# A change to a kernel

A Trainium2 kernel in raw Bass. Each change is traced through the code before it is run; then its result is given, and at the end why.

## The inputs

From the reference program:

~~~python
D_MODEL = 1024
BATCH = 1
SEQ = 256
DEPTH = 2
D_FF = 2816
N_EVEN = (DEPTH + 1) // 2
N_ODD = DEPTH // 2
N_ADA = 9
EPS = 1e-6
NEG_INF = -1e30
Q_BLOCK = 128
CONV_WIDTH = 512
CONV_GROUPS = 8
CONV_TAPS = 3
MLA_HEADS = 8
MLA_NOPE = 64
MLA_ROPE = 32
MLA_V = 64
Q_LORA = 256
KV_LORA = 128
ROPE_THETA = 10000.0
HY_IN = 3 * CONV_WIDTH + Q_LORA + KV_LORA + MLA_ROPE
HY_MIX = CONV_WIDTH + MLA_HEADS * MLA_V
NSA_HEADS = 16
NSA_KV_HEADS = 2
NSA_GROUP = NSA_HEADS // NSA_KV_HEADS
NSA_DK = 64
CMP_BLOCK = 32
CMP_STRIDE = 16
CMP_HID = 128
SLC_BLOCK = 64
N_SEL = 8
WINDOW = 512
FORCE_SCORE = 1e4
NSA_KV_W = 2 * NSA_KV_HEADS * NSA_DK
NSA_IN = NSA_HEADS * NSA_DK + 3 * NSA_KV_W + 3 * NSA_HEADS
N_MIXERS = 2
CONV_WIDTH_2 = 31
N_HEADS = 8
HEAD_DIM = 64
QK_WIDTH = N_HEADS * 2 * HEAD_DIM
V_WIDTH = N_HEADS * 2 * HEAD_DIM
RMS_EPS = 1e-6
SUBLN_EPS = 1e-5
LN_EPS = 1e-5
N_CONV_LAYERS = (DEPTH + 1) // 2
N_ATTN_LAYERS = DEPTH // 2
_drawn_inputs = setup_inputs
def setup_inputs(seed=0):
    out = dict(first_inputs(seed))
    for name, value in second_inputs(seed + 1).items():
        if name != "x":
            out[name + "_2"] = value
    return out
def setup_inputs(seed=0):
    import zlib
    import numpy as np
    out = dict(_drawn_inputs(seed))
    spreads = {}
    factors = {'norm_g': 3.615,
     'hy_q_norm': 8.0,
     'hy_kv_norm': 8.0,
     'nsa_cmp_pe': 21.264,
     'nsa_gate_b': 23.262,
     'attn_lambda_q1_2': 6.694,
     'attn_lambda_q2_2': 3.944,
     'conv_b_pw1_2': 2.667,
     'conv_ln_b_2': 2.809}
    for name, (base, spread) in spreads.items():
        noise = np.random.default_rng([zlib.crc32(name.encode()), seed]).standard_normal(out[name].shape)
        drawn = base * np.exp(spread * noise) if base else spread * noise
        out[name] = __import__('jax').numpy.asarray(drawn.astype(out[name].dtype))
    for name, factor in factors.items():
        out[name] = (out[name] * factor).astype(out[name].dtype)
    return out
~~~

## The kernel

This version passes the check below. Parts that the changes do not touch are left out, as marked.

~~~python
import math
from contextlib import ExitStack
from itertools import groupby
import numpy as np
import concourse.bass as bass
from concourse import mybir
F32 = mybir.dt.float32
F32R = mybir.dt.float32r
BF16 = mybir.dt.bfloat16
I32 = mybir.dt.int32
ALU = mybir.AluOpType
ACT = mybir.ActivationFunctionType
AXX = mybir.AxisListType.X
P = 128
T = 256
TT = T // P
D = 1024
KD = D // P
# ... lines 19 to 21 left out
SLAB = 2048
EPS = 1e-6
DVE_TAPS = 20
NADA = 9
PAIR = 4
# ... lines 27 to 36 left out
    at = 0
# ... lines 38 to 49 left out
NCMP = (T - 32) // 16 + 1
# ... lines 51 to 65 left out
class Count(dict):
    def take(self, name, n=1):
        v = self.get(name, 0)
        self[name] = v + n
        return v
def program(nc, x_in, pos_in, vec_in, con_in, ada_in, stream_in, out):
    ctx = ExitStack()
    with ctx:
# ... lines 74 to 79 left out
        raw = [sb(f"raw{s}", [P, SLAB]) for s in range(3)]
        hi = [sb(f"hi{s}", [P, SLAB], F32R) for s in range(3)]
        lo = [sb(f"lo{s}", [P, SLAB], F32R) for s in range(3)]
        ada_raw = sb("ada_raw", [P, 2, 2 * SLAB])
        ada_acc = sb("ada_acc", [P, PAIR * P])
        x = sb("x", [P, KD, T])
        hf = sb("hf", [P, KD, T])
# ... lines 87 to 89 left out
        gf = sb("gf", [P, 2 * T])
# ... lines 91 to 100 left out
        mod = sb("mod", [P, 2 * NADA * KD])
        gain = sb("gain", [P, KD])
# ... lines 103 to 108 left out
        one = sb("one", [P, 2])
# ... lines 110 to 132 left out
        AB = ps("AB", [P, 2, 512])
        M = ps("M", [P, 512])
        N = ps("N", [P, 512])
# ... lines 136 to 143 left out
        ada_in_ = [sem(f"ada_in{s}") for s in range(3)]
        ada_mac = sem("ada_mac")
        ada_cols = sem("ada_cols")
        ada_first = sem("ada_first")
        ada_part = sem("ada_part")
        ada_late = [sem(f"ada_late{s}") for s in range(2)]
        ada_mod = sem("ada_mod")
# ... lines 151 to 158 left out
        rstd_ready = sem("rstd_ready")
        u_ready = sem("u_ready")
# ... lines 161 to 223 left out
        def v(name, i=0, n=1, rows=slice(None)):
            at = VEC[name][0] + i
            return vec[rows, at:at + n]
        def modv(layer, j, k=0, n=1):
            at = (layer * NADA + j) * KD + k
            return mod[:, at:at + n]
# ... lines 230 to 247 left out
        NSLAB = sum({"ffn": 3 * NSTEP, "hybrid": 14, "nsa": 16, "conformer": 12, "diff": 16}.get(kind, 0)
# ... lines 249 to 261 left out
        WIDE = P
        def ada_chunks(buf):
            if buf < 2:
                w = ada_raw[:, buf, :].rearrange("p (k n) -> p k n", k=KD)
                return [w[:, k, :] for k in range(KD)]
# ... lines 267 to 273 stand in the diff
        DIFF_SLABS = [4 * part + j for j in range(4) for part in range(3)] + [12, 13, 14, 15]
        def score_bank(g, lead):
            b = g % (lead + 1)
            return Y[:, 2 * b:2 * b + 2, :].rearrange("p k t -> p (k t)") if b < 2 else AB[:, 0, :]
        def turn_bank(G):
            return Y[:, 4 + 2 * (G % 2):6 + 2 * (G % 2), :].rearrange("p k t -> p (k t)")
        def out_bank(bt):
            return M if bt % 2 == 0 else N
# ... lines 282 to 285 left out
        blocks = [hf[:, 2 * kv:2 * kv + 2, :].rearrange("p k t -> p (k t)")[:, 0:32 * NCMP] for kv in range(2)]
        kcz = small[:, 8:8 + 4 * NCMP].rearrange("p (m n) -> p m n", m=2)
        vblk = [hf[0:4 * NCMP, 6 + g, :] for g in range(2)]
# ... lines 289 to 294 left out
        diag += [ada_raw[:, 1, i * SLAB:(i + 1) * SLAB].rearrange("p (n m) -> p n m", m=P) for i in range(2)]
# ... lines 296 to 351 left out
        def y_bank(b):
            return Y[:, 2 * b:2 * b + 2, :].rearrange("p k t -> p (k t)")
# ... lines 354 to 357 left out
        ab_tok = by_token(AB[:, :, :])
        def tok(t_):
            return t_[:, :].rearrange("p (t n) -> p t n", t=TT)
        def result_bank(eng, c, n, b):
            last = c["slab"] - c["ahead"] - 1
# ... lines 363 to 370 left out
        def _(sp):
            c = Count()
            def load(slot, slab, n):
                if not isinstance(n, int) or n:
                    sp.wait_ge(lo_done[slot], n)
                sp.dma_start(raw[slot][:, :], stream_in[bass.ds(slab, 1), :, :].rearrange("a p n -> (a p) n")
                             ).then_inc(raw_in[slot], 16)
            def next_slab():
                j = c.take("slab")
                load(j % 3, j, j // 3)
            def load_unit(slot, first, part, n):
                if not isinstance(n, int) or n:
                    sp.wait_ge(lo_done[slot], n)
                sp.dma_start(raw[slot][:, :].rearrange("p (s n) -> p s n", s=2),
                             stream_in[bass.ds(first, 2), :, part * SLAB // 2:(part + 1) * SLAB // 2].rearrange(
                                 "s p n -> p s n")).then_inc(raw_in[slot], 16)
            def next_unit(part):
                j = c.take("slab")
                load_unit(j % 3, j - part, part, j // 3)
            def load_ada(buf, q, done):
                if done is not None:
                    sp.wait_ge(ada_mac, done)
                sp.dma_start(ada_raw[:, buf, :], ada_in[bass.ds(q, 1), :, :].rearrange("a p n -> (a p) n")
                             ).then_inc(ada_in_[buf], 16)
            def begin():
                sp.dma_start(vec[:, :], vec_in).then_inc(vec_loaded, 16)
# ... lines 397 to 407 stand in the diff
                    sp.dma_start(ada_raw[:, 0, half], ada_in[3, :, half]).then_inc(ada_late[n], 16)
                next_unit(1)
                sp.dma_start(qT[:, 0, :].bitcast(I32), pos_in.partition_broadcast(P)).then_inc(pos_loaded, 16)
            def ffn(f):
                q0, n_ada = ADA_FFN.get(f, (0, 0))
# ... lines 413 to 416 left out
                if f == 0:
                    sp.wait_ge(ada_first, ADA_BEGIN)
                j0 = c.take("slab", 3 * NSTEP - 3) - 1
                (sa, na), (sb_, nb), (sw, nw) = step_slots(j0)
                def step(i, ada, a):
                    load_unit(sb_, i * 3 + (j0 - 3), 1, i + nb)
                    load(sw, i * 3 + (j0 - 1), i + nw)
                    if ada:
                        load_ada(0, i + (q0 - 1), i * KD + KD * (q0 - 1 - ADA_PE))
                    if a:
                        load_unit(sa, i * 3 + j0, 0, i + (na + 1))
                for flags, run in groupby(range(1, NSTEP), lambda i: (i <= n_ada, i < NSTEP - 1)):
                    run = list(run)
                    with sp.Fori(run[0], run[-1] + 1) as i:
# ... lines 431 to 438 left out
            def hybrid():
# ... lines 440 to 445 left out
                load_ada(0, ADA_MIX[0], KD * (ADA_MIX[0] - ADA_PE))
                some(HY_SLABS[3:9])
                load_ada(0, ADA_MIX[1], KD * (ADA_MIX[1] - ADA_PE))
                some(HY_SLABS[9:14])
            def end():
                for k in range(0, KD, 2):
                    sp.wait_ge(x_new, c["x_new"] - KD + k + 2)
                    sp.dma_start(out[:, k:k + 2, :], x[:, k:k + 2, :]).then_inc(stored, 16)
                sp.wait_ge(stored, 16 * KD // 2)
# ... lines 455 to 461 left out
        def _(pe):
# ... lines 463 to 467 left out
            def cols(q):
                pe.wait_ge(ada_mac, q * KD + KD * (1 - ADA_PE))
                for j in range(PAIR):
                    mm = nc.tensor.matmul(M[:, j * WIDE:(j + 1) * WIDE], ada_acc[:, j * P:(j + 1) * P],
                                          one[:, 0:1].to_broadcast([P, WIDE]), start=True, stop=True)
                mm.then_inc(ada_cols, 1)
            def keep_warm(n):
                for _ in range(n):
                    nc.tensor.matmul(AB[:, 1, :], zero_b[:, 0:P], zero_b[:, :], start=True, stop=True)
            def begin():
                def acc_cols(q, n, acc):
                    pe.wait_ge(ada_mac, n * KD)
                    for j in range(PAIR):
                        mm = nc.tensor.matmul(first_bank(q)[:, j * WIDE:(j + 1) * WIDE], acc[:, j * P:(j + 1) * P],
                                              one[:, 0:1].to_broadcast([P, WIDE]), start=True, stop=True)
                    mm.then_inc(ada_first, 1)
                def matvec(q, buf):
                    w = ada_chunks(buf)
                    for j in range(PAIR):
                        for k in range(KD):
                            mm = nc.tensor.matmul(first_bank(q)[:, j * WIDE:(j + 1) * WIDE],
                                                  w[k][:, j * P:(j + 1) * P], cact[:, k:k + 1].to_broadcast([P, WIDE]),
                                                  start=(k == 0), stop=(k == KD - 1))
                    mm.then_inc(ada_first, 1)
                pe.wait_ge(const_ready, 1)
                pe.wait_ge(act_ready, 1)
# ... lines 494 to 504 stand in the diff
                    for k in range(KD // 2):
# ... lines 506 to 512 stand in the diff
                                          one[:, 0:1].to_broadcast([P, WIDE]), start=False, stop=True,
                                          skip_group_check=True)
                mm.then_inc(ada_first, 1)
            def sums(parts, ones_):
                for i, (done, n, sq) in enumerate(parts):
                    pe.wait_ge(done, n)
                    for t in range(TT):
                        mm = nc.tensor.matmul(M[:, t * WIDE:(t + 1) * WIDE], sq[:, t * P:(t + 1) * P], ones_[:, 0:WIDE],
# ... lines 521 to 523 left out
            def spread(fill=None):
                if fill:
                    keep_warm(fill[0])
                pe.wait_ge(root_ready, TT * c.take("stat") + TT)
                for t in range(TT):
                    mm = nc.tensor.matmul(N[:, t * P:(t + 1) * P], root[:, t:t + 1].to_broadcast([P, P]),
                                          ident[:, :], start=True, stop=True)
                mm.then_inc(rstd_ready, 1)
                if fill:
                    keep_warm(fill[1])
            def stat(n_chunks, ones_, base=0):
                s0 = c.take("sq", n_chunks)
                sums([(sq_ready, s0 + k + 1, hf[:, base + k, :]) for k in range(n_chunks)], ones_)
                spread()
            def tree_sums(sq):
                s0, p0 = c.take("sq", KD), c.take("pair", 3)
                sums([(sq_ready, s0 + 5, sq[:, 4, :]), (sq_ready, s0 + 6, sq[:, 5, :]),
                      (pair_ready, p0 + 3, sq[:, 0, :]), (sq_ready, s0 + 7, sq[:, 6, :]),
                      (sq_ready, s0 + 8, sq[:, 7, :])], ones[1024])
            def stat_tree(sq):
                tree_sums(sq)
                spread(fill=(4, 5))
            def norm(n):
                if n in DEFERRED:
                    c.take("sq", KD)
                elif n >= 6:
                    stat(KD, ones[1024])
                elif n:
                    stat_tree(hf)
# ... lines 553 to 561 left out
                return nc.tensor.matmul(out_, h_lo[:, k, at], w_hi, start=False, stop=stop)
            def up(slot, part):
                w_hi, w_lo = unit(slot)
                for t in range(TT):
                    for kk in range(KD // 2):
# ... lines 567 to 576 stand in the diff
                        k = part * KD // 2 + kk
                        if k:
                            wait_h(k)
                            for t in range(TT):
                                mm = mm3_tok(y_tok[:, t], k, t, w_hi[:, kk], w_lo[:, kk], False, k == KD - 1)
                            continue
                        pe.wait_ge(hh_ready, c["h"] - KD + 1)
                        for t in range(TT):
                            for w in (w_hi, w_lo):
                                nc.tensor.matmul(y_tok[:, t], h_hi[:, 0, t * P:(t + 1) * P], w[:, 0], start=w is w_hi,
                                                 stop=False)
                        wait_h(0)
                        for t in range(TT):
                            nc.tensor.matmul(y_tok[:, t], h_lo[:, 0, t * P:(t + 1) * P], w_hi[:, 0], start=False,
                                             stop=False)
                    mm.then_inc(used[j % 3], 1)
            def turn_gated(done):
                pe.wait_ge(gf_done, done)
                for t in range(TT):
                    for cc in range(2):
                        mm = nc.tensor.transpose(N[:, cc * T + t * P:cc * T + (t + 1) * P],
                                                 gf[:, t * T + cc * P:t * T + (cc + 1) * P], ident[:, :])
# ... lines 599 to 628 left out
            def down(slot, t_hi=g_hi, t_lo=g_lo, first=False, last=False, between=None):
                for n in range(KD):
                    if n == KD // 2 and between:
                        between()
# ... lines 633 to 635 left out
                                 t_hi[:, cc * T:(cc + 1) * T], t_lo[:, cc * T:(cc + 1) * T],
                                 first and n % 2 == 0 and cc == 0, False, skip_group_check=True)
                    if last and n % 2 and n < KD - 1:
                        mm.then_inc(y_ready, 1)
                mm.then_inc(used[slot], 1)
# ... lines 641 to 647 stand in the diff
                ring = step_slots(c.take("slab", 3 * NSTEP - 3))
                def step(i, ada, first=False, last=False):
                    pe.wait_ge(lo_done[ring[0][0]], i + (ring[0][1] + 1))
                    up(ring[0][0], 0)
                    if first:
# ... lines 653 to 661 left out
                    down(ring[2][0], first=first, between=behind if last else None)
# ... lines 663 to 677 left out
            def final():
                stat_tree(hf)
            READERS = {"a": read_act, "d": read_dve, "c": cu_done, "y": yc_done, "h": hid_ready, "m": cmp_copied,
                       "g": gate_in, "e": lam_exp}
            def result(*readers):
# ... lines 683 to 688 left out
                return AB[:, o % 2, :]
# ... lines 690 to 716 left out
            def out_product_of(h0):
                parts_of = {}
                def part(j, chunks):
# ... lines 720 to 730 left out
                return part
# ... lines 732 to 741 left out
            def attention(groups, lead, beside=None):
                g0 = c.take("grp", len(groups))
                b0 = c.take("batch", groups[-1]["batch"] + 1)
                def scores(g):
# ... lines 746 to 750 left out
                    if "mask" in gr:
                        bank = score_bank(g, lead)
                        w = gr["room"] if not gr.get("flat") else 2 * gr["room"]
# ... lines 754 to 757 left out
                        n, r = gr.get("heads", len(gr["units"])), r_ap.shape[-1]
                        out_ = bank[:, 0:n * gr["room"]].rearrange("p (u r) -> p u r", u=n)[:, :, m_at:m_at + r]
                        nc.tensor.matmul(out_, l_ap, r_ap.unsqueeze(1).to_broadcast([P, n, r]), start=False, stop=True,
# ... lines 761 to 769 left out
                def transposes(g):
# ... lines 771 to 777 left out
                    if gr.get("flat"):
# ... lines 779 to 782 left out
                    for u in range(gr.get("maps", len(gr["units"]))):
# ... lines 784 to 816 left out
            def hybrid():
# ... lines 818 to 829 left out
                features(halves(y_bank(0)))
                s0 = c.take("sq", 3)
                for k in range(3):
                    pe.wait_ge(sq_ready, s0 + k + 1)
                    for t in range(TT):
                        at = (k // 2 * TT + t) * WIDE
                        mm = nc.tensor.matmul(M[:, at:at + WIDE], hf[:, k, t * P:(t + 1) * P],
                                              ones[(256, 256, 128)[k]][:, 0:WIDE], start=(k == 0 and t == 0), stop=(k > 0),
                                              skip_group_check=True)
                mm.then_inc(stat_ready, 2)
                half(0, y_bank(1))
                pe.wait_ge(root_ready, TT * c.take("stat", 2) + 2 * TT)
                for i in range(2 * TT):
                    mm = nc.tensor.matmul(N[:, i * P:(i + 1) * P], root4[:, i:i + 1].to_broadcast([P, P]), ident[:, :],
                                          start=True, stop=True)
                mm.then_inc(rstd_ready, 2)
# ... lines 846 to 882 left out
                pe.wait_ge(ada_mod, ADA_MIX[0] + 1)
# ... lines 884 to 929 left out
            def nsa():
# ... lines 931 to 996 left out
                for g in range(2):
                    mm = nc.tensor.matmul(N[0:4 * NCMP, P + g * 64:P + (g + 1) * 64], hid4[:, g, :],
# ... lines 999 to 1005 left out
                def only(reader):
                    pe.wait_ge(*single[-1])
                    single.append(reader)
                    return AB[:, 1, :]
                def query_part(j, part):
                    if part == 0:
                        held["w"], held["outs"] = slab(), halves(only((read_act, c.take("read_a") + 1)))
                        keys_read["q", j] = c["read_a"]
                    parts(held["w"], held["outs"], (2 * part, 2 * part + 1))
# ... lines 1015 to 1023 left out
                beside = {8 * (j - 1) + s_: (lambda j=j, some=some: [query_part(j, part) for part in some])
                          for j in range(1, 4) for s_, some in enumerate(((0,), (1,), (2,), (3,), (4,), (5, 6), (7,)))}
                part = out_product_of(c["h"])
                beside.update({25: lambda: turn_pair(0), 27: lambda: turn_pair(1), 30: lambda: turn_pair(2),
                               34: lambda: part(0, range(0, 2))})
                attention(nsa_groups(), LEAD["nsa"], beside)
                part(0, range(2, 6))
                turn_pair(3)
                part(1, range(0, 6))
                for j in range(2):
                    part(j, range(6, KD))
# ... lines 1035 to 1037 left out
            def conformer():
# ... lines 1039 to 1052 left out
                for k in range(KD):
                    pe.wait_ge(dw_done, k + 1)
                    mm = nc.tensor.matmul(N[:, 0:T], ones[1024][:, :], qT[:, k, :], start=(k == 0), stop=(k == KD - 1))
                mm.then_inc(mean_ready, 1)
                s0 = c.take("sq", KD)
                sums([(sq_ready, s0 + k + 1, hf[:, k, :]) for k in range(KD)], ones[1024])
                spread(fill=(4, 8))
                out_product()
            def diff():
# ... lines 1062 to 1116 left out
                part = out_product_of(c["h"])
                beside.update({12: lambda: turn_pair(0), 13: lambda: turn_pair(1), 16: lambda: part(0, range(0, 4))})
                attention(diff_groups(), LEAD["diff"], beside)
                part(1, range(0, 4))
                turn_pair(2)
                turn_pair(3)
                for j in range(2):
                    part(j, range(4, KD))
# ... lines 1125 to 1133 left out
        def _(pool):
# ... lines 1135 to 1143 left out
            for kind, *a in plan:
                if kind == "conformer" or kind == "norm" and a[0] >= 6:
                    c.take("sq", KD)
                elif kind in ("norm", "final"):
                    tree(hf)
# ... lines 1149 to 1153 left out
        def _(act):
            c = Count()
            def link(ins):
                act_n = c.take("link") + 1
                ins.then_inc(act_link, 1)
                act.wait_ge(act_link, act_n)
# ... lines 1160 to 1164 left out
            def next_slab():
                if c.get("ahead", 0):
                    c["ahead"] -= 1
                else:
                    j = c.take("slab")
                    split(j % 3, j // 3)
            def ahead(n=2):
                n = min(n, NSLAB - c.get("slab", 0))
                for _ in range(n):
                    next_slab()
                c["ahead"] = n
            def begin():
                act.wait_ge(vec_loaded, 16)
                nc.scalar.activation(cact[:, :], v("c", 0, 8), ACT.Silu).then_inc(act_ready, 1)
                act.wait_ge(const_ready, 1)
                sqrt_table()
                act.wait_ge(x_loaded, 16)
# ... lines 1182 to 1188 stand in the diff
            def sqrt_table():
                nc.scalar.activation(eps_[:, 1:2], eps_[:, 0:1], ACT.Sqrt)
            def squares():
                for k in range(KD):
                    if c.get("x_new"):
                        act.wait_ge(x_new, c["x_new"] - KD + k + 1)
                    nc.scalar.activation(hf[:, k, :], x[:, k, :], ACT.Square).then_inc(sq_ready, 1)
# ... lines 1196 to 1199 left out
            def norm(n):
                c.take("hh", KD)
                if n in DEFERRED:
                    g = pre_gain(n)
                    for k in range(KD):
                        act.wait_ge(x_new, c["x_new"] - KD + k + 1)
                        nc.scalar.activation(h_hi[:, k, :], x[:, k, :], ACT.Copy, scale=g[:, k:k + 1]
                                             ).then_inc(hh_ready, 1)
                        nc.scalar.activation(hf[:, k, :], x[:, k, :], ACT.Square).then_inc(sq_ready, 1)
                    return
                u0 = c.take("u", KD)
                if n:
# ... lines 1212 to 1217 stand in the diff
                                             bias=modv(n // 3, 3 * (n % 3), k)).then_inc(hh_ready, 1)
                    else:
                        nc.scalar.activation(h_hi[:, k, :], hf[:, k, :], ACT.Copy).then_inc(hh_ready, 1)
            def g_split(g, to=g_hi):
                act.wait_ge(g_turned, g + 1)
                nc.scalar.activation(to[:, :], N[:, :], ACT.Copy).then_inc(ghi_done, 1)
            def ffn(f):
# ... lines 1225 to 1239 left out
                def step(i, a_, slot_b, n_b, first=False, a=True):
                    if first and f >= 4:
                        split(sb_, i + nb)
                        act.wait_ge(root_ready, TT * c["stat"] + TT)
# ... lines 1244 to 1263 left out
                if f >= 4:
                    c.take("stat")
# ... lines 1266 to 1268 left out
                c["ahead"] = n_ahead
            def add(n):
                c.take("x_new", KD)
                if n >= 6:
                    last = c["slab"] - c["ahead"] - 1
# ... lines 1274 to 1288 left out
                    if n % 3 == 1:
                        c["ahead"] = 2
                    else:
                        act.wait_ge(gate_set, c.take("gate_set") + 1)
                        for k in (KD - 2, KD - 1):
                            nc.scalar.activation(hf[:, k, :], Y[:, k, :], ACT.Copy, scale=gate[:, k:k + 1]
                                                 ).then_inc(yg_last, 1)
                    deviation()
            def final():
                for k in range(KD):
                    act.wait_ge(x_new, c["x_new"] - KD + k + 1)
                    nc.scalar.activation(hf[:, k, :], x[:, k, :], ACT.Square).then_inc(sq_ready, 1)
                deviation()
                c.take("x_new", KD)
            def start_mixer():
                c["base"] = c["slab"] - c["ahead"]
# ... lines 1305 to 1311 left out
            def bank():
                return AB[:, c.take("res") % 2, :]
# ... lines 1314 to 1318 left out
            def attention(groups, lead, beside=None, evict=None):
                g0 = c.take("grp", len(groups))
                b0 = c.take("batch", groups[-1]["batch"] + 1)
                for s_, gr in enumerate(groups):
# ... lines 1323 to 1341 left out
                    for u in range(gr.get("heads", len(gr["units"]))):
# ... lines 1343 to 1362 left out
            def hybrid():
# ... lines 1364 to 1367 left out
                for n, (to, k1) in enumerate(((0, 2), (2, 1))):
# ... lines 1369 to 1372 left out
                    for k in range(k1):
                        nc.scalar.activation(hf[:, to + k, :], vt[:, n, k * T:(k + 1) * T], ACT.Square
# ... lines 1375 to 1384 left out
                copy_u(0, 2, y_bank(0))
                act.wait_ge(stat_ready, c.take("stat", 2) + 2)
                nc.scalar.activation(root4[:, :], M[:, 0:2 * TT * WIDE:WIDE], ACT.Sqrt, bias=eps_[:, 0:1]
                                     ).then_inc(sqrt_ready, 1)
                next_slab()
                for k in range(2):
                    act.wait_ge(lat_u, k + 1)
                    nc.scalar.activation(g_hi[:, k * T:(k + 1) * T], gf[:, k * T:(k + 1) * T], ACT.Copy
                                         ).then_inc(lat_hi, 1)
                act.wait_ge(lat_u, 3)
                nc.scalar.activation(z_hi[:, 0:T], hf[:, 3, :], ACT.Copy).then_inc(lat_hi, 1)
                copy_u(1, 3, y_bank(1))
                next_slab()
                banks = [AB[:, 0, :], AB[:, 1, :], y_bank(2), y_bank(3)]
# ... lines 1399 to 1404 left out
                copy_u(2, 5, N)
                act.wait_ge(kr_ready, 2)
                for t in range(TT):
                    passing()
                    read(nc.scalar.activation(vt[:, t, 0:512], y_bank(t), ACT.Copy))
# ... lines 1410 to 1434 left out
            def nsa():
# ... lines 1436 to 1438 left out
                for kv in range(2):
# ... lines 1440 to 1442 left out
                    to = (silu, gf)[kv]
# ... lines 1444 to 1467 left out
                nc.scalar.activation(gate_rows, y_bank(2)[0:48, 0:T], ACT.Copy).then_inc(gate_copied, 1)
# ... lines 1469 to 1473 left out
                for g in range(2):
                    ins = nc.scalar.activation(
                        hid4[:, g, :].rearrange("p (u n) -> p u n", u=4),
                        N[:, g:g + 2 * (NCMP - 1) + 1:2].unsqueeze(1).to_broadcast([P, 4, NCMP]), ACT.Silu)
# ... lines 1478 to 1491 left out
                def turn_pair(pair):
                    turn(2, first=2 * pair, own=AB[:, 1, :])
                beside = {8 * (j - 1) + 6: (lambda j=j: queries(j, AB[:, 1, :])) for j in range(1, 4)}
# ... lines 1495 to 1501 left out
                ahead()
            def conformer():
# ... lines 1504 to 1524 left out
                for k in range(KD):
                    act.wait_ge(cen_ready, k + 1)
                    nc.scalar.activation(hf[:, k, :], qT[:, k, :], ACT.Square).then_inc(sq_ready, 1)
# ... lines 1528 to 1530 left out
                for k in range(KD + 1):
                    if k < KD:
                        act.wait_ge(ln_u, k + 1)
                        nc.scalar.activation(kT[:, k, :], hf[:, k, :], ACT.Silu, bias=v("ln_b", k)).then_inc(ln_silu, 1)
# ... lines 1535 to 1539 left out
            def diff():
# ... lines 1541 to 1562 left out
                def turn_pair(pair):
                    turn(2, gain_=gain[:, 0:1], first=2 * pair)
# ... lines 1565 to 1571 left out
                def evict(b_, b0):
# ... lines 1573 to 1578 left out
                    for h in range(2):
                        ins = nc.scalar.activation(hf[:, b_, h * P:(h + 1) * P], o[:, h * P:(h + 1) * P], ACT.Square,
# ... lines 1581 to 1598 left out
        def _(dve):
            c = Count()
            def link(ins):
                n = c.take("link") + 1
                ins.then_inc(dve_link, 1)
                dve.wait_ge(dve_link, n)
# ... lines 1605 to 1608 left out
            def next_slab():
                if c.get("ahead", 0):
                    c["ahead"] -= 1
                else:
                    j = c.take("slab")
                    split(j % 3, j // 3)
            def ahead(n=2):
                n = min(n, NSLAB - c.get("slab", 0))
                for _ in range(n):
                    next_slab()
                c["ahead"] = n
            def low_part(j, part):
                slot, at = j % 3, slice(part * SLAB // 2, (part + 1) * SLAB // 2)
                dve.wait_ge(hi_done[slot], j // 3 + 1)
                nc.vector.tensor_tensor(lo[slot][:, at], raw[slot][:, at], hi[slot][:, at].bitcast(F32), ALU.subtract
                                        ).then_inc(lo_done[slot] if part else lo_half, 1)
            def second_half():
                if "half_of" in c:
                    low_part(c.pop("half_of"), 1)
            def mac(buf, q, n, acc=ada_acc):
                dve.wait_ge(ada_in_[buf], n * 16 + 16)
                w = ada_chunks(buf)
                nc.vector.tensor_scalar(acc[:, :], w[0], cact[:, 0:1], None, ALU.mult).then_inc(ada_mac, 1)
                for k in range(1, KD):
                    dve.wait_ge(ada_mac, q * KD + (k - ADA_PE * KD))
                    nc.vector.scalar_tensor_tensor(acc[:, :], w[k], cact[:, k:k + 1], acc[:, :],
                                                   ALU.mult, ALU.add).then_inc(ada_mac, 1)
            def first_mod(q, n):
                dve.wait_ge(ada_first, n)
                nc.vector.tensor_tensor(mod[:, q * PAIR:(q + 1) * PAIR], first_bank(q)[:, 0:PAIR * WIDE:WIDE],
                                        v("ada_b", q * PAIR, PAIR), ALU.add).then_inc(ada_mod, 1)
            def mod_out(q):
                dve.wait_ge(ada_cols, q + (1 - ADA_BEGIN))
                at = q * PAIR
                b = vec[:, bass.ds(at + VEC["ada_b"][0], PAIR)]
                nc.vector.tensor_tensor(mod[:, bass.ds(at, PAIR)], M[:, 0:PAIR * WIDE:WIDE], b, ALU.add).then_inc(ada_mod, 1)
            def begin():
                nc.vector.memset(one[:, :], 1.0)
# ... lines 1647 to 1656 left out
                con = hf[:, :, :].rearrange("p k t -> p (k t)")
# ... lines 1658 to 1660 left out
                nc.vector.tensor_copy(dist_b[:, :, :].rearrange("p a b -> p (a b)"),
                                      con[:, CON["dist"]:CON["dist"] + TT * T])
                nc.vector.tensor_copy(cmp_b[:, :, :].rearrange("p a b -> p (a b)"),
                                      con[:, CON["cmp"]:CON["cmp"] + TT * NCMP])
                for h in range(8):
# ... lines 1666 to 1677 stand in the diff
                    if k == KD // 2:
                        ins = nc.vector.tensor_scalar(ada_acc[:, :], w[k], cact[:, k:k + 1], None, ALU.mult)
                    else:
                        dve.wait_ge(ada_part, k - KD // 2)
# ... lines 1682 to 1692 stand in the diff
                c1 = 6.28125
                c2 = 2 * pi - c1
                ang, turns, cos_in = qT[:, 1, :], qT[:, 2, :], qT[:, 3, :]
                dve.wait_ge(pos_loaded, 16)
                dve.wait_ge(const_ready, 2)
# ... lines 1698 to 1718 left out
            def root_of(eps, scale=None):
                dve.wait_ge(stat_ready, c.take("stat") + 1)
                vh, tmp = var[:, 0:TT], var[:, TT:2 * TT]
                link(nc.vector.tensor_scalar(vh, M[:, 0:TT * WIDE:WIDE], eps, -0.5, ALU.add, ALU.mult))
# ... lines 1723 to 1742 left out
            def root_of_sqrt(eps=EPS):
                c.take("stat")
                vh, tmp = var[:, 0:TT], var[:, TT:2 * TT]
                dve.wait_ge(sqrt_ready, c.take("sqrt") + 1)
                nc.vector.tensor_scalar(vh, M[:, 0:TT * WIDE:WIDE], eps, -0.5, ALU.add, ALU.mult).then_inc(dve_link, 1)
                c.take("link")
                link(nc.vector.reciprocal(root[:, :], root[:, :]))
                for t in range(TT):
                    y = root[:, t:t + 1]
                    nc.vector.scalar_tensor_tensor(tmp[:, t:t + 1], y, y, vh[:, t:t + 1], ALU.mult, ALU.mult
                                                   ).then_inc(dve_link, 1)
                at = c.take("link", TT)
                for t in range(TT):
                    y = root[:, t:t + 1]
                    dve.wait_ge(dve_link, at + t + 1)
                    nc.vector.scalar_tensor_tensor(y, tmp[:, t:t + 1], 1.5, y, ALU.add, ALU.mult
                                                   ).then_inc(root_ready, 1)
            def rstd_of(eps, scale=None, copy=True):
                root_of(eps, scale)
                dve.wait_ge(rstd_ready, c["stat"] - c.get("unspread", 0))
                if copy:
                    link(nc.vector.tensor_copy(rstd[:, :], N[:, 0:T]))
# ... lines 1765 to 1768 left out
            def square_sum(n):
                dve.wait_ge(sq_ready, SQ_DONE["norm", n])
                for m in (KD // 2, KD // 4):
                    link(nc.vector.tensor_tensor(hf[:, 0:m, :], hf[:, 0:m, :], hf[:, m:2 * m, :], ALU.add))
                nc.vector.tensor_tensor(rstd[:, :], hf[:, 0, :], hf[:, 1, :], ALU.add).then_inc(acc_ready, 1)
            def norm(n):
                if n in DEFERRED:
                    c.take("hh", KD)
                    c.take("h", KD)
                    square_sum(n)
# ... lines 1779 to 1787 stand in the diff
                if n >= 6:
                    second_half()
                if n:
                    root_of_sqrt()
                    dve.wait_ge(rstd_ready, c["stat"] - c.get("unspread", 0))
                u0 = c.take("u", KD)
# ... lines 1794 to 1804 stand in the diff
                        if n < 6:
                            ins = nc.vector.scalar_tensor_tensor(
                                h_lo[:, j, :], hf[:, j, :], modv(n // 3, 3 * (n % 3), j),
                                h_hi[:, j, :].bitcast(F32), ALU.add, ALU.subtract)
                        else:
# ... lines 1810 to 1816 stand in the diff
                nc.vector.tensor_tensor(tok(gf), tok(silu), b, ALU.mult).then_inc(gf_done, 1)
            def gate_scaled(g, b):
                dve.wait_ge(silu_done, g + 1)
                for t in range(TT):
                    at = slice(t * T, (t + 1) * T)
                    ins = nc.vector.scalar_tensor_tensor(gf[:, at], b[:, t], root[:, t:t + 1], silu[:, at], ALU.mult,
                                                         ALU.mult)
                ins.then_inc(gf_done, 1)
            def gate_lo(g, to_hi=g_hi, to_lo=g_lo):
                dve.wait_ge(ghi_done, g + 1)
                nc.vector.tensor_tensor(to_lo[:, :], N[:, :], to_hi[:, :].bitcast(F32), ALU.subtract
                                        ).then_inc(glo_done, 1)
            def ffn(f):
                q0, n_ada = ADA_FFN.get(f, (0, 0))
                a0 = c.take("ada0", n_ada)
# ... lines 1832 to 1835 left out
                if f >= 4:
                    root_of(EPS)
                    c.take("unspread")
# ... lines 1839 to 1869 left out
                if n_ada:
                    c["mod"] = q0 + n_ada
            def add(n):
# ... lines 1873 to 1876 left out
                yg0 = (n - 6) * KD - 2 * c.get("by_act", 0)
                def gates_():
                    if n < 6:
                        if c.get("last_mod"):
                            mod_out(c.pop("last_mod"))
                        dve.wait_ge(ada_mod, c["mod"])
                        g_src = modv(n // 3, 3 * (n % 3) + 2, 0, KD)
# ... lines 1884 to 1897 left out
                def second_low():
                    if n_ahead:
                        low_part(j0 + 1, 0)
                        c["half_of"] = j0 + 1
                def out_of(b):
# ... lines 1903 to 1906 left out
                    for k in (2 * b, 2 * b + 1):
# ... lines 1908 to 1910 left out
                        else:
                            nc.vector.tensor_scalar(hf[:, k, :], Y[:, k, :], gate[:, k:k + 1],
# ... lines 1913 to 1935 left out
                c["ahead"] = n_ahead
                if n < 6:
                    return
                root_of_sqrt()
                dve.wait_ge(rstd_ready, c["stat"] - c.get("unspread", 0))
# ... lines 1941 to 1943 left out
                for k in range(KD + 2):
                    if k < KD:
# ... lines 1946 to 1949 left out
                        nc.vector.tensor_tensor(hf[:, k, :], hf[:, k, :], N[:, 0:T], ALU.mult).then_inc(dve_link, 1)
                        c.take("link")
                    if k == 0 or 2 <= k <= KD:
                        j = max(k - 1, 0)
                        dve.wait_ge(dve_link, c["link"] - (1 if 0 < k < KD else 0))
                        nc.vector.tensor_tensor(x[:, j, :], x[:, j, :], hf[:, j, :], ALU.add).then_inc(x_new, 1)
# ... lines 1956 to 1959 left out
            def final():
                c.take("x_new", KD)
                root_of_sqrt()
                dve.wait_ge(rstd_ready, c["stat"] - c.get("unspread", 0))
                for k in range(KD + 1):
                    if k < KD:
                        nc.vector.scalar_tensor_tensor(x[:, k, :], x[:, k, :], v("final_g", k), N[:, 0:T],
# ... lines 1967 to 1971 left out
            def start_mixer():
                c["base"] = c["slab"] - c["ahead"]
# ... lines 1974 to 1978 left out
            def bank():
                return AB[:, c.take("res") % 2, :]
# ... lines 1981 to 1993 left out
            def attention(groups, lead, batch, beside=None):
# ... lines 1995 to 1997 left out
                for s_ in range(n + lead + 2):
                    if s_ < n:
                        G, gr = g0 + s_, groups[s_]
                        nu = gr.get("heads", len(gr["units"]))
# ... lines 2002 to 2009 left out
                    if lead <= s_ < n + lead:
# ... lines 2011 to 2014 left out
                        if gr.get("flat"):
# ... lines 2016 to 2039 left out
            def hybrid():
# ... lines 2041 to 2052 left out
                nc.vector.tensor_scalar(vh, M[:, 0:2 * TT * WIDE:WIDE], EPS, -0.5, ALU.add, ALU.mult).then_inc(dve_link, 1)
# ... lines 2054 to 2060 left out
                dve.wait_ge(rstd_ready, c["stat"] - c.get("unspread", 0))
                for k in range(2):
                    nc.vector.scalar_tensor_tensor(gf[:, k * T:(k + 1) * T], vt[:, 0, k * T:(k + 1) * T],
                                                   q_gain[:, k:k + 1], N[:, 0:T], ALU.mult, ALU.mult).then_inc(lat_u, 1)
# ... lines 2065 to 2076 left out
                nc.vector.tensor_tensor(hf[64:96, 1, :], hf[64:96, 1, :], rstd[64:96, :], ALU.add).then_inc(kr_sum, 1)
# ... lines 2078 to 2136 left out
            def nsa():
# ... lines 2138 to 2151 left out
                for kv in range(2):
# ... lines 2153 to 2157 left out
                    to = blocks[kv].rearrange("p (j n g) -> p g j n", n=NCMP, g=2)
# ... lines 2159 to 2195 left out
                def batch(b_, bt):
                    j, rest = divmod(b_, 4)
                    t, second = divmod(rest, 2)
                    if second:
                        w, at, to = 256, 8, silu
                    else:
                        w, at, to = 512, 0, gf
# ... lines 2203 to 2232 left out
            def conformer():
# ... lines 2234 to 2275 left out
                dve.wait_ge(rstd_ready, c["stat"] - c.get("unspread", 0))
# ... lines 2277 to 2287 left out
            def diff():
# ... lines 2289 to 2317 left out
                def batch(b_, bt):
# ... lines 2319 to 2332 left out
                    nc.vector.tensor_tensor(o, o, rec[:, 0:4].rearrange("p (t h) -> p t h", t=TT).unsqueeze(3
                                            ).to_broadcast([P, TT, 2, P]), ALU.mult).then_inc(ot_ready, 1)
# ... lines 2335 to 2461 left out
~~~

## The check

Each version is built for the chip and then run in the instruction-level simulator with its race detector on. The run must end, and the outputs must be finite and agree with the reference within bounds. A version can fail by a data race, a semaphore race, a deadlock, NaN or inf, wrong values, a read of memory that it has not written, or a refusal by the build. The simulator fills memory that was never written with NaN and refuses most reads of bytes that still belong to an earlier tile. The race detector takes semaphore waits and drains, with what follows from them, as order. Queue order serves between TensorE's matmuls and transposes, except in the row-tile case below; on another engine it does not order a compute instruction's write after an earlier compute instruction's read, whatever the distance. It also counts as data races, when nothing orders them, two engines on one PSUM bank and 32-partition quadrant, reads included; two matmuls from different row tiles of one tiling mode into one bank and quadrant; and two Pool instructions in which different Q7 cores both read or both write the same 16 partitions, the cores being counted from each operand's start partition. A wait on an engine's compute instruction covers its earlier compute instructions. Most reads of SBUF or PSUM bytes last written under another tensor's name are refused, padding included.

## Change 1, to the kernel above

~~~diff
--- before.py
+++ after.py
@@ -267,7 +267,7 @@
             return [t[:, 2 * k:2 * k + 2, :].rearrange("p a b -> p (a b)") for t in
                     (kT[:, :, :], vt[:, :, :].rearrange("p a (b t) -> p (a b) t", t=T)) for k in range(KD // 2)]
         def first_bank(q):
-            return [y_bank(2), AB[:, 0, :], AB[:, 1, :], y_bank(3)][q]
+            return [y_bank(2), AB[:, 1, :], AB[:, 0, :], y_bank(3)][q]
         LEAD = {"mla": 1, "nsa": 2, "diff": 1}
         HY_SLABS = [0, 1, 2, 3, 5, 4, 6, 7, 8, 9, 10, 11, 12, 13]
         NSA_SLABS = [4, 5, 6, 7, 10, 9, 0, 11, 8, 1, 2, 3, 12, 13, 14, 15]
@@ -397,11 +397,11 @@
                 load_ada(0, 0, None)
                 for n, to in enumerate((kT[:, :, :].rearrange("p k t -> p (k t)"),
                                         vt[:, :, :].rearrange("p a b -> p (a b)"))):
-                    sp.dma_start(to, ada_in[1, :, n * SLAB:(n + 1) * SLAB]).then_inc(ada_in_[2], 16)
+                    sp.dma_start(to, ada_in[2, :, n * SLAB:(n + 1) * SLAB]).then_inc(ada_in_[2], 16)
                 sp.dma_start(x[:, :, :], x_in).then_inc(x_loaded, 16)
                 sp.dma_start(hf[:, :, :].rearrange("p k t -> p (k t)")[:, 0:NCON], con_in).then_inc(con_loaded, 16)
-                load_ada(1, 2, None)
                 next_unit(0)
+                load_ada(1, 1, None)
                 sp.wait_ge(ada_mac, KD)
                 for n in range(2):
                     half = slice(n * SLAB, (n + 1) * SLAB)
@@ -494,11 +494,11 @@
                 pe.wait_ge(ada_in_[0], 16)
                 keep_warm(10)
                 pe.wait_ge(ada_in_[2], 32)
-                matvec(1, 2)
+                matvec(2, 2)
+                tree_sums(hf)
                 acc_cols(0, 1, ada_acc)
-                tree_sums(hf)
-                keep_warm(10)
-                acc_cols(2, 2, gf)
+                spread(fill=(4, 5))
+            def begin_late():
                 pe.wait_ge(ada_late[0], 16)
                 w = ada_chunks(0)
                 for j in range(PAIR):
@@ -506,7 +506,11 @@
                         nc.tensor.matmul(first_bank(3)[:, j * WIDE:(j + 1) * WIDE], w[k][:, j * P:(j + 1) * P],
                                          cact[:, k:k + 1].to_broadcast([P, WIDE]), start=(j == 0 and k == 0), stop=False,
                                          skip_group_check=True)
-                spread()
+                pe.wait_ge(ada_mac, 2 * KD)
+                for j in range(PAIR):
+                    mm = nc.tensor.matmul(first_bank(1)[:, j * WIDE:(j + 1) * WIDE], gf[:, j * P:(j + 1) * P],
+                                          one[:, 0:1].to_broadcast([P, WIDE]), start=True, stop=True)
+                mm.then_inc(ada_first, 1)
                 pe.wait_ge(ada_part, KD // 2)
                 for j in range(PAIR):
                     mm = nc.tensor.matmul(first_bank(3)[:, j * WIDE:(j + 1) * WIDE], ada_acc[:, j * P:(j + 1) * P],
@@ -567,10 +571,12 @@
                         k = part * KD // 2 + kk
                         mm = mm3_tok(ab_tok[:, t], k, t, w_hi[:, kk], w_lo[:, kk], k == 0, k == KD - 1)
                 mm.then_inc(used[slot], 1)
-            def first_up():
+            def first_up(between=None):
                 c.take("half")
                 js = [c.take("slab") for _ in range(2)]
                 for part, j in enumerate(js):
+                    if part and between:
+                        between()
                     pe.wait_ge(lo_done[j % 3], j // 3 + 1)
                     w_hi, w_lo = unit(j % 3)
                     for kk in range(KD // 2):
@@ -641,7 +647,7 @@
             def ffn(f):
                 q0, n_ada = ADA_FFN.get(f, (0, 0))
                 g0 = c.take("g", NSTEP)
-                first_up()
+                first_up(begin_late if f == 0 else None)
                 if f >= 4:
                     sums([(acc_ready, f - 3, rstd)], ones[1024])
                     c.take("stat")
@@ -1182,7 +1188,7 @@
                 act.wait_ge(const_ready, 2)
                 squares()
                 deviation()
-                ahead(2)
+                next_slab()
             def deviation(eps=eps_):
                 act.wait_ge(stat_ready, c.take("stat") + 1)
                 nc.scalar.activation(root[:, :], M[:, 0:TT * WIDE:WIDE], ACT.Sqrt, bias=eps[:, 0:1]).then_inc(sqrt_ready, 1)
@@ -1212,6 +1218,9 @@
                     squares()
                     deviation()
                 for k in range(KD):
+                    if n == 0 and k == KD // 2:
+                        next_slab()
+                        c["ahead"] = 2
                     act.wait_ge(u_ready, u0 + k + 1)
                     if n < 6:
                         nc.scalar.activation(h_hi[:, k, :], hf[:, k, :], ACT.Identity,
@@ -1666,12 +1675,16 @@
                     nc.vector.tensor_scalar(slope_b[:, h, :], con[:, 0:P], -SLOPES[h], None, ALU.mult)
                 nc.vector.tensor_copy(small[:, 0:4], con[:, CON["row_ok"]:CON["row_ok"] + 4]
                                       ).then_inc(const_ready, 1)
+                root_of_sqrt()
+                first_mod(2, 1)
+                first_mod(0, 2)
+                next_slab()
+                dve.wait_ge(rstd_ready, c["stat"] - c.get("unspread", 0))
+                c["half_of"] = c.take("slab")
+                c["ahead"] = 2
+                c["ada0"] = 1
+            def begin_late():
                 mac(1, ADA_PE + 1, 0, gf)
-                root_of_sqrt()
-                first_mod(1, 1)
-                first_mod(0, 2)
-                first_mod(2, 3)
-                next_slab()
                 dve.wait_ge(ada_late[1], 16)
                 w = ada_chunks(0)
                 for k in range(KD // 2, KD):
@@ -1682,11 +1695,9 @@
                         ins = nc.vector.scalar_tensor_tensor(ada_acc[:, :], w[k], cact[:, k:k + 1], ada_acc[:, :],
                                                              ALU.mult, ALU.add)
                     ins.then_inc(ada_part, 1)
-                c["half_of"] = c.take("slab")
-                c["ahead"] = 2
+                low_part(c["half_of"], 0)
+                first_mod(1, 3)
                 first_mod(3, 4)
-                dve.wait_ge(rstd_ready, c["stat"] - c.get("unspread", 0))
-                c["ada0"] = 1
             def rope_angles():
                 pi = math.pi
                 big = 1.5 * 2.0 ** 23
@@ -1779,9 +1790,10 @@
                     return
                 if n < 6:
                     l, j = divmod(n, 3)
-                    dve.wait_ge(ada_mod, c["mod"])
-                    link(nc.vector.scalar_tensor_tensor(gain[:, :], modv(l, 3 * j + 1, 0, KD), 1.0,
-                                                        v("norm_g", n * KD, KD), ALU.add, ALU.mult))
+                    dve.wait_ge(ada_mod, c["mod"] if n else 2)
+                    at, m = n * KD, KD if n else KD // 2
+                    link(nc.vector.scalar_tensor_tensor(gain[:, 0:m], modv(l, 3 * j + 1, 0, m), 1.0,
+                                                        v("norm_g", at, m), ALU.add, ALU.mult))
                     g = gain[:, :]
                 else:
                     g = pre_gain(n)
@@ -1794,11 +1806,10 @@
                 hh0 = c.take("hh", KD)
                 c.take("h", KD)
                 for k in range(KD + 1):
-                    if k < KD:
+                    late = n == 0 and k == KD // 2
+                    if k < KD and not late:
                         nc.vector.scalar_tensor_tensor(hf[:, k, :], x[:, k, :], g[:, k:k + 1], N[:, 0:T],
                                                        ALU.mult, ALU.mult).then_inc(u_ready, 1)
-                    if n == 0 and k == 0:
-                        low_part(c["half_of"], 0)
                     if k:
                         j = k - 1
                         dve.wait_ge(hh_ready, hh0 + k)
@@ -1810,7 +1821,14 @@
                             ins = nc.vector.tensor_tensor(h_lo[:, j, :], hf[:, j, :], h_hi[:, j, :].bitcast(F32),
                                                           ALU.subtract)
                         ins.then_inc(h_ready, 1)
-                    if k == 3:
+                    if late:
+                        begin_late()
+                        dve.wait_ge(ada_mod, c["mod"])
+                        link(nc.vector.scalar_tensor_tensor(gain[:, k:KD], modv(0, 1, k, KD - k), 1.0,
+                                                            v("norm_g", k, KD - k), ALU.add, ALU.mult))
+                        nc.vector.scalar_tensor_tensor(hf[:, k, :], x[:, k, :], g[:, k:k + 1], N[:, 0:T],
+                                                       ALU.mult, ALU.mult).then_inc(u_ready, 1)
+                    if k == (KD // 2 if n == 0 else 3):
                         second_half()
             def gate_mul(g, b):
                 dve.wait_ge(silu_done, g + 1)
~~~

### Trace

1. Hunks in order. `first_bank`: q=1 moves to `AB[:,1,:]`, q=2 to `AB[:,0,:]`. SP: `kT`/`vt` receive ada block 2, `ada_raw[:,1]` block 1, and that load now follows `next_unit(0)`. PE `begin`: `matvec(2,2)`, `tree_sums`, `acc_cols(0)`, filled spread; a new `begin_late` holds the q=3 and q=1 products. `first_up` gains a hook, used by `ffn(0)`. ACT: slab 0 split in `begin`, slab 1 in `norm(0)` at k=4. DVE: `begin` keeps q=2, q=0 and slab 0; `begin_late` holds q=1, q=3 and half of slab 1. `norm(0)` builds `gain` in two halves, calling `begin_late` at k=4.

2. Do the half-sized dependencies name the right columns? `mod` column is `(layer*9+j)*8+k`, and block q fills 4q..4q+3. So q0 is shift k=0..3, q1 shift 4..7, q2 scale 0..3, q3 scale 4..7. The first half of `norm(0)` needs q0 and q2, which `first_mod(2, 1)` and `first_mod(0, 2)` supply. The second half needs q1 and q3, both in `begin_late`. The first gain reads `modv(0,1,0,4)` = columns 8..11 (q2), the late one `modv(0,1,4,4)` = 12..15 (q3). The conditional parses as `at=0, m=4`; for other n, m=8 as before.

3. Does data follow its block number? Block 2 lands in buffer 2, `ada_in_[2]` reaches 32, and `matvec(2, 2)` writes `first_bank(2)` = AB0. Block 1 lands in buffer 1; `mac(1, ADA_PE + 1, 0, gf)` fills `gf`, and PE multiplies it into `first_bank(1)` = AB1. Block 3 goes to `first_bank(3)`. `ada_first` order is 1 for q2, 2 for q0, 3 for q1, 4 for q3, and the DVE calls wait on exactly those values.

4. Are the `ada_mac` counts right? q0 brings it to 8. `mac(1,...)` waits on (ADA_PE+1)·8 + k − ADA_PE·8 = 8+k: 9 for k=1, 12 for k=4, 15 for k=7, ending at 16. PE waits `2 * KD` = 16. SP's wait of 8 still precedes the overwrite of buffer 0.

5. Is there a cycle through `begin`? DVE raises `const_ready`, then waits in `root_of_sqrt` for `sqrt_ready`. ACT needs `stat_ready`, which follows PE's `tree_sums`; that needs `sq_ready` and the pair sum. ACT's squares wait on `x_loaded` and `const_ready` 2. PE's `matvec` beforehand needs only DMAs and `cact`. PE then does `acc_cols(0)` on `ada_mac` 8; DVE emits `root_ready` before asking for `ada_first` 2. PE's `spread` gets `root_ready` 2. DVE's `next_slab` takes slab 0, which ACT splits in its own `next_slab`. No loop appears.

6. PE reaches `first_up` part 0: `lo_done[0]` 1, then h chunks 0..3. DVE at k=0 issues u 1; k=1..3 issue u 2..4 and h_lo 0..2. At k=4, `late` skips the ordinary u, waits `hh_ready` 4, issues h_lo 3, then enters `begin_late`. ACT's first four trips need u 1..4 only. Thus part 0 completes without the late half.

7. Can the late stage deadlock? ACT at k=4 runs `next_slab()` before its wait on u 5; its ahead count is still unset, so slab 1 is split, then `c["ahead"] = 2`. It needs `raw_in[1]`, sent by SP after `ada_mac` 8. DVE's `low_part(c["half_of"], 0)` needs `hi_done[1]` 1, just supplied. PE enters `between()` after part 0: `ada_late[0]`, `ada_mac` 16, increment to 3, `ada_part` 4, increment to 4. DVE supplies 16 and the four `ada_part` before waiting for 3 and 4. Then DVE issues u 5 and `second_half`, raising `lo_done[1]`; PE's part 1 gets that and h 4. At k=5 DVE waits `hh_ready` 5, from u 5. At k=8 it finishes h 7. All eight u increments occur once, in order.

8. SP in `ffn(0)` waits `sp.wait_ge(ada_first, ADA_BEGIN)`, now met in mid `first_up`. Could PE need a slab behind that wait? `first_up` takes two slabs, both sent by SP's `begin`. No starvation. Buffer 0 is free by then, since PE's last `ada_first` follows `ada_part` 4, hence DVE's reads.

9. PSUM pairs. `first_mod(2,1)` reads AB0 while PE may be on N, y_bank(2) or `keep_warm`'s AB1: distinct banks. That is what the swap achieves, as the fill of `spread` writes AB1. `first_mod(0,2)` reads y_bank(2), beside PE on N and AB1; part 0 cannot begin until `hh_ready`, after it. `first_mod(1,3)` reads AB1 while PE writes y_bank(3); `first_mod(3,4)` reads y_bank(3) when PE's next work awaits `lo_done[1]` and h 4, both after it. N is read by DVE through k=7, and `begin_late` on PE never writes N. The next N write follows `gf_done`.

10. Accumulation groups. Part 0 leaves sums open in `y_tok` while `begin_late` clears bits in y_bank(3) and AB1. The Trainium skill on PSUM says a first matmul clears its own bank only. Does `y_tok` avoid banks 2 and 3 of Y? Its definition is left out; the printed lines show no overlap. Within y_bank(3), only j=0,k=0 starts; other column blocks overwrite where bits are clear, and the `ada_acc` product adds. AB1's interleaved `start=True` is in another bank.

11. SBUF hazards. `ada_acc` is rewritten in `begin_late` after DVE waited `ada_first` 2, which covers PE's read. `gf` is read by PE before increment 3; the later `gate_mul` depends on subsequent PE work. `gain[:,4:8]` touches columns that no pending u reads, and `link` orders its reader. `hf[:,k]` overwrites squares only after `rstd_ready`, which follows `tree_sums`. ACT's bias `modv(0,0,k)` for k≥4 is behind u 5, behind the `ada_mod` wait. `c["mod"]` is set in lines left out; u 5 follows `first_mod(1, 3)` in any case.

12. Bookkeeping. `low_part` leaves `half_of`; `second_half` pops it at k=4, so the two parts still raise `lo_half` and `lo_done[1]` once each. `stat`, `sq` and `pair` are taken once in PE `begin`, as before. Names: PE's `begin_late` uses only outer helpers, not `acc_cols` or `matvec`; DVE's uses `mac`, `first_mod`, `low_part`, all in scope.

13. No fault was found in the printed lines. The riskiest access is `begin_late` writing y_bank(3) and AB1 amid open `y_tok` sums; the guards are the separate banks of `first_bank` and `wait_h(k)` before part 1. What remains open is the hidden placement of `y_tok`. The forecast is a pass.

Verdict before the run: it passes the check (chance of passing: 86 in 100).

### Result

The version passed the check.

## Why change 1 passed

A near version failed with a data race:

~~~text
PsumBankConflict: PSUM bank conflict (core 0): DVE READ(AB) and the earlier PE WRITE(AB) both use PSUM bank 5, partitions 0-31, and nothing orders them: the earlier instruction is PE instruction #60 and engine DVE is only synchronized with PE instructions through #52.
Prior Instruction I-813 :  PE Matmult out=[dt.float32@AB_set+512:[[1024, 128], [1, 512]]] in=[dt.bfloat16@zero_b_set:[[512, 128], [1, 512]], dt.bfloat16@zero_b_set:[[512, 128], [1, 128]]] start_tensor_calc=True stop_tensor_calc=True tile_size=(128, 128) tile_position=(0, 0) 
[cut]
~~~

From that version to this one:

~~~diff
--- before.py
+++ after.py
@@ -268,5 +268,5 @@
                     (kT[:, :, :], vt[:, :, :].rearrange("p a (b t) -> p (a b) t", t=T)) for k in range(KD // 2)]
         def first_bank(q):
-            return [y_bank(2), AB[:, 0, :], AB[:, 1, :], y_bank(3)][q]
+            return [y_bank(2), AB[:, 1, :], AB[:, 0, :], y_bank(3)][q]
         LEAD = {"mla": 1, "nsa": 2, "diff": 1}
         HY_SLABS = [0, 1, 2, 3, 5, 4, 6, 7, 8, 9, 10, 11, 12, 13]
~~~

The weak spot is DVE's early `first_mod(2, 1)`. It waits only for `ada_first` 1, while PE goes on to `acc_cols(0, 1, ada_acc)` and `spread(fill=(4, 5))`, whose `keep_warm` writes `AB[:, 1, :]`. What keeps it right is `return [y_bank(2), AB[:, 1, :], AB[:, 0, :], y_bank(3)][q]`: q=2 is read from AB0, which those fills do not touch.

The near version read q=2 from `AB[:, 1, :]`. Its message names a DVE read of AB and a PE matmul of `zero_b` into bank 5, with DVE synchronized through PE #52 and the writer at #60. Counting PE matmuls from the start of `begin` gives 10 warm, 32 in `matvec`, 10 in `tree_sums` (to 52), 4 in `acc_cols`, 4 of fill (to 60). The pair is therefore likely the fourth fill matmul and `first_mod(2, 1)`.

Here AB1 holds q=1. PE writes it in `begin_late`, after both fills, and `first_mod(1, 3)` waits for the third `ada_first`, so that wait also covers the fills. The rule, two engines on one PSUM bank and quadrant without order, comes from the check and the message; the PSUM skill page calls the same pairing a hardware error.

The trace in hindsight. The forecast was right. Step 9 decided it: it set AB0 against "`keep_warm`'s AB1" and said the swap achieves the separation, which is the line that the near run turns on. Step 13 ranks the y_bank(3) and AB1 writes as riskier, though the near failure lies in the read that step 9 closed. Step 10 left the place of `y_tok` open, and step 11 the value of `c["mod"]`; step 8 also relied on `ADA_BEGIN`, whose value is not printed. The pass settles these for the simulator only.

To carry over. When a PSUM read is moved earlier, list the filler matmuls the other engine may still issue after the increment it waits on, and check that their bank differs from the one read.
